# A change to a kernel

A Trainium2 kernel in Tile for eight cores. Each change is traced through the code before it is run; then its result is given, and at the end why.

## The inputs

From the reference program:

~~~python
D_MODEL = 1024
BATCH = 1
SEQ = 1024
DEPTH = 2
N_EVEN = (DEPTH + 1) // 2
N_ODD = DEPTH // 2
ALPHA = (2.0 * DEPTH) ** 0.25
BETA = (8.0 * DEPTH) ** -0.25
LN_EPS = 1e-5
CONV_DIM = D_MODEL // 2
CONV_WIDTH = 31
SGU_DIM = D_MODEL // 2
SGU_GROUPS = 4
SGU_GROUP_DIM = SGU_DIM // SGU_GROUPS
CHUNK = 128
AB_IN = 2 * CONV_DIM + 2 * SGU_DIM
AB_MIX = CONV_DIM + SGU_DIM
RWKV_HEAD = 64
RWKV_HEADS = D_MODEL // RWKV_HEAD
DECAY_LORA = 64
AAA_LORA = 64
GATE_LORA = 128
GN_EPS = 64e-5
FFN_HIDDEN = -(-8 * D_MODEL // (3 * 256)) * 256
kernel_name = 'hybrid_conv_sgu_rwkv7_deepnorm'
~~~

The reference program's inputs, by name, type and shape, before any split over the cores:

~~~text
x: bfloat16 [1, 1024, 1024]
ab_w_in: bfloat16 [1, 1024, 2048]
ab_b_in: bfloat16 [1, 2048]
conv_w: bfloat16 [1, 31, 1, 512]
conv_b: bfloat16 [1, 512]
conv_norm_g: bfloat16 [1, 512]
conv_norm_b: bfloat16 [1, 512]
sgu_norm_g: bfloat16 [1, 512]
sgu_norm_b: bfloat16 [1, 512]
sgu_w: bfloat16 [1, 4, 128, 128]
sgu_b: bfloat16 [1, 4, 128]
ab_w_out: bfloat16 [1, 1024, 1024]
ab_b_out: bfloat16 [1, 1024]
rwkv_mu: bfloat16 [1, 6, 1024]
rwkv_w_rkv: bfloat16 [1, 3, 1024, 1024]
rwkv_w0: bfloat16 [1, 1024]
rwkv_w_w1: bfloat16 [1, 1024, 64]
rwkv_w_w2: bfloat16 [1, 64, 1024]
rwkv_a0: bfloat16 [1, 1024]
rwkv_a_w1: bfloat16 [1, 1024, 64]
rwkv_a_w2: bfloat16 [1, 64, 1024]
rwkv_g_w1: bfloat16 [1, 1024, 128]
rwkv_g_w2: bfloat16 [1, 128, 1024]
rwkv_k_k: bfloat16 [1, 1024]
rwkv_k_a: bfloat16 [1, 1024]
rwkv_r_k: bfloat16 [1, 16, 64]
rwkv_ln_g: bfloat16 [1, 1024]
rwkv_ln_b: bfloat16 [1, 1024]
rwkv_w_out: bfloat16 [1, 1024, 1024]
ffn_w_in: bfloat16 [2, 1024, 5632]
ffn_w_out: bfloat16 [2, 2816, 1024]
ln_mix_g: bfloat16 [2, 1024]
ln_mix_b: bfloat16 [2, 1024]
ln_ffn_g: bfloat16 [2, 1024]
ln_ffn_b: bfloat16 [2, 1024]
~~~

## The kernel

This version passes the check below.

~~~python
import math
from contextlib import ExitStack
import ml_dtypes
import numpy as np
import concourse.bass as bass
from concourse import mybir
from concourse.kernels.custom_comms.mesh import tile_mesh_allgather_device, tile_mesh_alltoall_device
from concourse.libnrt import PhysicalAddress, get_dma_mask_from_physical, logical_to_physical_core_id
BF = mybir.dt.bfloat16
F32 = mybir.dt.float32
ACT = mybir.ActivationFunctionType
OP = mybir.AluOpType
AX = mybir.AxisListType
P = 128
D = 1024
KT = 8
FH = 2816
NHT = FH // P
ALPHA = 4.0 ** 0.25
LN_EPS = 1e-5
GN_EPS = 64e-5
DEC = math.exp(-0.5)
GROUPS = [list(range(8))]
_TAP = None
def input_shard_spec():
    return {}
def _consts():
    p = np.arange(P)
    cols = []
    off = {}
    def add(name, a):
        a = np.asarray(a, np.float32).reshape(P, -1)
        off[name] = (sum(c.shape[1] for c in cols), a.shape[1])
        cols.append(a)
    add("ident", np.eye(P))
    add("alphaI", ALPHA * np.eye(P))
    add("bones", (p[:, None] // 64 == p[None, :] // 64))
    add("hmask", (p[:, None] // 64 == np.arange(2)[None, :]))
    s = p % 64
    t = np.arange(64)
    strict = (s[:, None] < t[None, :]).astype(np.float32)
    incl = (s[:, None] <= t[None, :]).astype(np.float32)
    add("scmask", np.stack([incl, strict, incl], 1))
    add("cent", np.eye(P) - (p[:, None] // 64 == p[None, :] // 64) / 64.0)
    lv = []
    for C in (1, 2, 4, 8, 16, 32):
        tt = (p % 64)[:, None]
        ss = np.array([c for c in range(64) if (c // C) % 2 == 0])[None, :]
        lv.append((tt // (2 * C) == ss // (2 * C)) & ((tt // C) % 2 == 1))
    add("lvl", np.stack(lv, 1))
    add("lvlT0", -(((p % 64)[:, None] + 1) == (2 * np.arange(32) + 1)[None, :]).astype(np.float32))
    add("triU", (p[:, None] // 64 == p[None, :] // 64) & (p[:, None] <= p[None, :]))
    add("id64", (p % 64)[:, None] == t[None, :])
    add("ones", np.ones((P, P)))
    return np.concatenate(cols, 1).astype(ml_dtypes.bfloat16), off
def bc(ap, axis, n):
    a = ap.unsqueeze(axis)
    shape = list(a.shape)
    shape[axis] = n
    return a.to_broadcast(shape)
def kernel(tc, ins, outs):
    with ExitStack() as es:
        _kernel(tc, ins, outs, es)
def _kernel(tc, ins, outs, es):
    nc = tc.nc
    V, A, G, T, S = nc.vector, nc.scalar, nc.gpsimd, nc.tensor, nc.sync
    def tap(name, ap):
        if _TAP is not None:
            _TAP(nc, name, ap)
    cst = es.enter_context(tc.sbuf_pool(name="cst", bufs=1))
    wp = es.enter_context(tc.sbuf_pool(name="wp", bufs=8))
    ac = es.enter_context(tc.sbuf_pool(name="ac", bufs=1))
    sm = es.enter_context(tc.sbuf_pool(name="sm", bufs=4))
    ps = es.enter_context(tc.psum_pool(name="ps", bufs=5))
    l0s = ExitStack()
    l0 = l0s.enter_context(tc.sbuf_pool(name="l0", bufs=1))
    def bank(name, dt=F32):
        return ps.tile([P, 512 if dt == F32 else 1024], dt, tag="b", name=name)
    def fbank(name, dt=F32):
        return ps.tile([P, 512 if dt == F32 else 1024], dt, tag="f", name=name, bufs=3)
    def keep_warm(src, n, after):
        b = fbank("warm")
        with tc.issue_after(after.ins):
            for i in range(n):
                mm(b[:], ident, src, True, True)
    def mm(out, lhsT, rhs, start, stop):
        return T.matmul(out, lhsT, rhs, start=start, stop=stop, skip_group_check=True)
    x_in = ins["x"]
    carr, coff = _consts()
    cdram = nc.inline_tensor(carr, name="consts")
    fdram = nc.inline_tensor(
        np.repeat((np.arange(8) > 0).astype(np.float32)[:, None], P, 1), name="flags"
    )
    def chunk():
        return wp.tile([P, 4096], BF, tag="w", name="wch")
    def load_rows(w, n, c0=0, c1=None):
        K = w.shape[0] // P
        per = 4096 // n
        wr = w.rearrange("(k p) n -> p k n", p=P)
        out = []
        for k0 in list(range(0, K, per))[c0:c1]:
            kn = min(per, K - k0)
            c = chunk()
            cv = c[:, 0 : kn * n].rearrange("p (k n) -> p k n", n=n)
            S.dma_start(out=cv, in_=wr[:, k0 : k0 + kn, :])
            for j in range(kn):
                out.append(cv[:, j, :])
        return out
    def load_ffn_in(i, g0=0, g1=FH // 256):
        wr = ins["ffn_w_in"][i].rearrange("(k p) n -> p k n", p=P)
        out = []
        for g in range(g0, g1):
            c = chunk()
            cv = c[:].rearrange("p (u k n) -> p u k n", u=2, n=256)
            S.dma_start(out=cv[:, 0], in_=wr[:, :, g * 256 : (g + 1) * 256])
            S.dma_start(out=cv[:, 1], in_=wr[:, :, FH + g * 256 : FH + (g + 1) * 256])
            out.append(cv)
        return out
    cs = cst.tile([P, carr.shape[1]], BF, name="cs")
    S.dma_start(out=cs[:], in_=cdram[:, :])
    def C(name):
        o, n = coff[name]
        return cs[:, o : o + n]
    ident = C("ident")
    alphaI = C("alphaI")
    ones = C("ones")
    prow1 = l0.tile([124, P], BF, name="prow1")
    A.dma_start(out=prow1[:], in_=ins["conv_w"][0, :, 0, :].rearrange("k (m p) -> (k m) p", p=P))
    abr = ins["ab_w_in"][0].rearrange("(k p) n -> p k n", p=P)
    def load_ab(half, c, between=lambda: None):
        ch = chunk()
        cv = ch[:].rearrange("p (k n) -> p k n", n=1024)
        for k in range(0, 4, 2):
            S.dma_start(out=cv[:, k : k + 2, :], in_=abr[:, 4 * c + k : 4 * c + k + 2, half * 1024 : half * 1024 + 1024])
            between()
        return [cv[:, k, :] for k in range(4)]
    wabA = load_ab(0, 0)
    pid = nc.partition_id()
    prv = (pid + 7) % 8
    xt = l0.tile([P, D], BF, name="xt")
    S.dma_start(out=xt[:], in_=x_in[0, bass.ds(pid * P, P), :])
    xh = l0.tile([32, D], BF, name="xh")
    S.dma_start(out=xh[:], in_=x_in[0, bass.ds(prv * P + 96, 32), :])
    prow0 = l0.tile([16, P], BF, name="prow0")
    A.dma_start(out=prow0[:], in_=ins["ab_b_in"].rearrange("a b -> (a b)").rearrange("(m p) -> m p", p=P))
    flag = cst.tile([P, 1], F32, name="flag")
    G.dma_start(out=flag[:], in_=fdram[bass.ds(pid, 1), :].rearrange("a p -> p a"))
    rows = l0.tile([1, 512 + 512 + 1024 + 512], BF, name="rows")
    sgw = l0.tile([P, 4, P], BF, name="sgw")
    pcol = {"ab_b_in": (0, 0)}
    pt = {}
    def tposed(name, src, n):
        b = bank("b_" + name, BF)
        T.transpose(b[:, 0:n], src, ident[0:n, 0:n])
        o = cst.tile([P, n], F32, name=name)
        V.tensor_copy(o[:], b[:, 0:n])
        return o
    def PC(nm, j, n=1):
        which, r0 = pcol[nm]
        return pt[which][:, r0 + j : r0 + j + n]
    sng = l0.tile([P, 2, 512], BF, name="sng")
    def prow(idx, names):
        t = l0.tile([P, P], BF, name=f"prow{idx}x")
        r, loads = 0, []
        for nm in names:
            src = ins[nm]
            src = src.rearrange("a b c -> (a b c)") if len(src.shape) == 3 else src.rearrange("a b -> (a b)")
            n = src.shape[0] // P
            loads.append(lambda o=t[r : r + n, :], s=src.rearrange("(m p) -> m p", p=P): S.dma_start(out=o, in_=s))
            pcol[nm] = (idx, r)
            r += n
        return t, r, loads
    small = [
        lambda: S.dma_start(out=rows[0:1, 0:512], in_=ins["ab_b_in"][0:1, 1536:2048]),
        lambda: S.dma_start(out=rows[0:1, 512:1024], in_=ins["conv_b"][0:1, :]),
        lambda: S.dma_start(out=sgw[:], in_=ins["sgu_w"][0].rearrange("g t s -> t g s")),
        lambda: S.dma_start(out=rows[0:1, 2048:2560], in_=ins["sgu_b"].rearrange("a g t -> a (g t)")),
        lambda: S.dma_start(out=sng[:, 0, :], in_=ins["sgu_norm_g"][0:1, :].to_broadcast([P, 512])),
        lambda: S.dma_start(out=sng[:, 1, :], in_=ins["sgu_norm_b"][0:1, :].to_broadcast([P, 512])),
    ]
    prow2, n2, p2 = prow(1, ("conv_norm_g", "conv_norm_b", "ln_mix_g", "ln_mix_b", "ln_ffn_g", "ln_ffn_b"))
    small += p2
    small.append(lambda: S.dma_start(out=rows[0:1, 1024:2048], in_=ins["ab_b_out"][0:1, :]))
    def rest(n=1):
        for _ in range(n):
            if small:
                small.pop(0)()
    wabA += load_ab(0, 1, rest)
    wabU = load_ab(1, 0, rest) + load_ab(1, 1, rest)
    rest()
    wabo = load_rows(ins["ab_w_out"][0], D, 0, 1)
    rest(3)
    wabo += load_rows(ins["ab_w_out"][0], D, 1, 2)
    rest(2)
    wi0 = load_ffn_in(0, 0, 1)
    rest(2)
    wi0 += load_ffn_in(0, 1)
    wo0 = load_rows(ins["ffn_w_out"][0], D)
    prow3, n3, p3 = prow(2, ("rwkv_mu", "rwkv_k_k", "rwkv_k_a", "rwkv_r_k", "rwkv_ln_g", "rwkv_ln_b"))
    w1 = cst.tile([P, KT, 256], BF, name="w1")
    w2 = cst.tile([65, 2, D], BF, name="w2")
    gw2 = cst.tile([P, D], BF, name="gw2")
    for f in p3:
        f()
    S.dma_start(out=w1[:, :, 0:64], in_=ins["rwkv_w_w1"][0].rearrange("(k p) n -> p k n", p=P))
    S.dma_start(out=w1[:, :, 64:128], in_=ins["rwkv_a_w1"][0].rearrange("(k p) n -> p k n", p=P))
    S.dma_start(out=w1[:, :, 128:256], in_=ins["rwkv_g_w1"][0].rearrange("(k p) n -> p k n", p=P))
    S.dma_start(out=w2[0:64, 0, :], in_=ins["rwkv_w_w2"][0])
    S.dma_start(out=w2[0:64, 1, :], in_=ins["rwkv_a_w2"][0])
    S.dma_start(out=w2[64:65, 0, :], in_=ins["rwkv_w0"][0:1, :])
    S.dma_start(out=w2[64:65, 1, :], in_=ins["rwkv_a0"][0:1, :])
    xT = l0.tile([P, KT, 160], BF, name="xT0")
    cwT = tposed("cwT", prow1[:], 124)
    wb = fbank("warm")
    for i in range(7):
        mm(wb[:], ident, cs[:, 0:512], True, True)
    bx = [bank("bx0", BF), bank("bx1", BF)]
    for k in range(KT):
        T.transpose(bx[k // 4][:, (k % 4) * P : (k % 4 + 1) * P], xt[:, k * P : (k + 1) * P], ident)
    bh = bank("bh", BF)
    for k in range(KT):
        T.transpose(bh[:, k * 32 : (k + 1) * 32], xh[:, k * P : (k + 1) * P], ident[0:32, 0:32])
    dum = cst.tile([P, 1], F32, name="dum")
    dum2 = cst.tile([P, 1], F32, name="dum2")
    V.memset(dum[:], 1.0)
    def preload(f):
        return A.activation(dum2[:], dum[:], f)
    preload(ACT.Gelu_apprx_tanh)
    for h in range(2):
        (V.tensor_copy if h == 0 else A.copy)(
            xT[:, 4 * h : 4 * h + 4, 32:160], bx[h][:, 0:512].rearrange("p (k t) -> p k t", t=P))
    V.tensor_copy(xT[:, :, 0:32], bh[:, 0:256].rearrange("p (k t) -> p k t", t=32))
    pt[0] = tposed("p0", prow0[:], 16)
    hb = cst.tile([P, 4], F32, name="hb")
    V.tensor_scalar(hb[:], PC("ab_b_in", 4, 4), 0.5, None, OP.mult)
    nhalf = cst.tile([P, 1], F32, name="nhalf")
    V.memset(nhalf[:], -0.5)
    geps = cst.tile([P, 1], F32, name="geps")
    V.memset(geps[:], GN_EPS)
    def ln_stats(pieces):
        st = sm.tile([P, 6 * len(pieces)], F32, tag="st", name="st")
        for i, pc in enumerate(pieces):
            V.bn_stats(st[:, 6 * i : 6 * i + 6], pc)
        mv = sm.tile([P, 2], F32, tag="mv", name="mv")
        V.bn_aggr(mv[:], st[:])
        rs = sm.tile([P, 1], F32, tag="rs", name="rs")
        ve = sm.tile([P, 1], F32, tag="ve", name="ve")
        V.tensor_scalar(ve[:], mv[:, 1:2], LN_EPS, None, OP.add)
        G.tensor_tensor(rs[:], ve[:], nhalf[:], OP.pow)
        return mv, rs
    def ln_full(po, gname, layer, nm):
        mv, rs = ln_stats([po[0][:], po[1][:]])
        nb = sm.tile([P, 1], F32, tag="nb", name="nb")
        V.scalar_tensor_tensor(nb[:], mv[:, 0:1], -1.0, rs[:], OP.mult, OP.mult)
        xhat = ac.tile([P, D], BF, tag="xhat", name="xhat" + nm)
        for c in range(2):
            cc = slice(c * 256, c * 256 + 256)
            V.tensor_scalar(xhat[:, cc], po[0][:, cc], mv[:, 0:1], rs[:], OP.subtract, OP.mult)
            A.activation(xhat[:, 512 + c * 256 : 768 + c * 256], po[1][:, cc], ACT.Identity, bias=nb[:], scale=rs[:])
        return xhat
    def ln_transpose(xhat, gname, layer, nm):
        xTn = ac.tile([P, KT, P], BF, tag="xTs", bufs=2, name="xT" + nm)
        for ks in ((0, 1), (2, 3, 4), (5, 6, 7)):
            b = bank("bl", BF)
            for j, k in enumerate(ks):
                T.transpose(b[:, j * P : (j + 1) * P], xhat[:, k * P : (k + 1) * P], ident)
            for j, k in enumerate(ks):
                src = b[:, j * P : (j + 1) * P]
                g, bb = PC(gname + "_g", layer * 8 + k), PC(gname + "_b", layer * 8 + k)
                if k < 5:
                    V.tensor_scalar(xTn[:, k, :], src, g, bb, OP.mult, OP.add)
                else:
                    A.activation(xTn[:, k, :], src, ACT.Identity, bias=bb, scale=g)
        return xTn
    last_mm = [None]
    def out_proj(po, aT_, w, K, xTn, off=0, bias=None, order=None):
        order = order or list(range(K))
        split = K - 4
        def residual(n, start):
            for k in range(4 * n, 4 * n + 4):
                last_mm[0] = mm(po[n][:, (k % 4) * P : (k % 4 + 1) * P], xTn[:, k, off : off + P], alphaI,
                                start and k % 4 == 0, (not start) and k % 4 == 3)
        early = K == KT
        if early:
            for n in range(2):
                residual(n, True)
                if bias is not None:
                    mm(po[n][:], ones[0:1, :], bias[0:1, n * 512 : (n + 1) * 512], False, False)
        for i, k in enumerate(order[:split]):
            for n in range(2):
                mm(po[n][:], aT_[:, k, :], w[k][:, n * 512 : (n + 1) * 512], i == 0 and not early, False)
        for n in range(2):
            for i, k in enumerate(order[split:]):
                last_mm[0] = mm(po[n][:], aT_[:, k, :], w[k][:, n * 512 : (n + 1) * 512], False, early and i == 3)
            if not early:
                residual(n, False)
    def ffn(i, xTn, wi, wo):
        hT = ac.tile([P, NHT, P], BF, tag="hT", name=f"hT{i}")
        for g in range(FH // 256):
            b = bank("bf")
            for u in range(2):
                for m in range(2):
                    o = b[:, (u * 2 + m) * P : (u * 2 + m + 1) * P]
                    for k in range(KT):
                        mm(o, wi[g][:, u, k, m * P : (m + 1) * P], xTn[:, k, :], k == 0, k == KT - 1)
            sg = sm.tile([P, 256], BF, tag="sg", name="sg")
            A.activation(sg[:], b[:, 0:256], ACT.Silu)
            V.tensor_tensor(hT[:, 2 * g : 2 * g + 2, :].rearrange("p a t -> p (a t)"), sg[:], b[:, 256:512], OP.mult)
        po = [bank("bo0"), bank("bo1")]
        out_proj(po, hT, wo, NHT, xTn)
        return po, hT
    pa = [bank(f"pa{i}") for i in range(3)]
    pu = bank("pu")
    pv = bank("pv")
    for k in range(KT):
        for i in range(8):
            mm(pa[i // 3][:, (i % 3) * 160 : (i % 3) * 160 + 160], wabA[k][:, i * P : (i + 1) * P],
               xT[:, k, :], k == 0 and i % 3 == 0, k == KT - 1)
    yT = l0.tile([P, 4, 160], BF, name="yT")
    for m in range(4):
        th = sm.tile([P, 160], BF, tag="th", name="th")
        i = 4 + m
        A.activation(th[:], pa[i // 3][:, (i % 3) * 160 : (i % 3) * 160 + 160], ACT.Tanh, bias=hb[:, m : m + 1], scale=0.5)
        av = sm.tile([P, 160], BF, tag="av", name="av")
        V.tensor_scalar(av[:], pa[m // 3][:, (m % 3) * 160 : (m % 3) * 160 + 160], PC("ab_b_in", m), 0.5, OP.add, OP.mult)
        V.scalar_tensor_tensor(yT[:, m, :], th[:], 1.0, av[:], OP.add, OP.mult)
        V.tensor_scalar(yT[:, m, 0:32], yT[:, m, 0:32], flag[:], None, OP.mult)
    diag = l0.tile([P, 4, 31, P], BF, name="diag")
    for m in range(4):
        for k in range(31):
            sc = cwT[:, k * 4 + m : k * 4 + m + 1]
            if k % 2 == 0:
                V.tensor_scalar(diag[:, m, k, :], ident, sc, None, OP.mult)
            elif k % 4 == 1:
                A.activation(diag[:, m, k, :], ident, ACT.Copy, scale=sc)
            else:
                G.tensor_scalar(diag[:, m, k, :], ident, sc, None, OP.mult)
    for k in range(KT):
        mm(pv[:], xT[:, k, 32:160], wabU[k][:, 512:1024], k == 0, False)
        for m in range(4):
            mm(pu[:, m * P : (m + 1) * P], wabU[k][:, m * P : (m + 1) * P], xT[:, k, 32:160],
               k == 0 and m == 0, k == KT - 1)
    mm(pv[:], ones[0:1, :], rows[0:1, 0:512], False, True)
    vg = l0.tile([P, 512], F32, name="vg")
    A.activation(vg[:], pv[:], ACT.Gelu_apprx_tanh)
    uT = l0.tile([P, 4, P], BF, name="uT")
    for m in range(4):
        A.activation(uT[:, m, :], pu[:, m * P : (m + 1) * P], ACT.Gelu_apprx_tanh, bias=PC("ab_b_in", 8 + m))
    tap("yT", yT[:])
    pc = fbank("pc")
    mm(pc[:], ones[0:1, :], rows[0:1, 512:1024], True, False)
    for m in range(4):
        for k in range(31):
            lcv = mm(pc[:, m * P : (m + 1) * P], yT[:, m, 2 + k : 130 + k], diag[:, m, k, :], False, k == 30)
    for g in range(4):
        G.affine_select(sgw[:, g, :], sgw[:, g, :], pattern=[[-1, P]], compare_op=OP.is_ge,
                        fill=0.0, base=0, channel_multiplier=1)
    bw = fbank("bw", BF)
    for g in range(4):
        T.transpose(bw[:, g * P : (g + 1) * P], sgw[:, g, :], ident)
    sgT = l0.tile([P, 4, P], BF, name="sgT")
    V.tensor_copy(sgT[:], bw[:, 0:512].rearrange("p (g t) -> p g t", t=P))
    mv, rs = ln_stats([vg[:]])
    vn = l0.tile([P, 512], BF, name="vn")
    V.tensor_scalar(vn[:], vg[:], mv[:, 0:1], rs[:], OP.subtract, OP.mult)
    V.tensor_tensor(vn[:], vn[:], sng[:, 0, :], OP.mult)
    V.tensor_tensor(vn[:], vn[:], sng[:, 1, :], OP.add)
    psv = fbank("psv")
    for g in range(4):
        mm(psv[:, g * P : (g + 1) * P], vn[:, g * P : (g + 1) * P], sgT[:, g, :], g == 0, False)
    for g in range(4):
        mm(psv[:, g * P : (g + 1) * P], ones[0:1, :], rows[0:1, 2048 + g * P : 2048 + (g + 1) * P], False, g == 3)
    mixT = l0.tile([P, KT, P], BF, name="mixT")
    V.tensor_tensor(mixT[:, 4:8, :].rearrange("p a t -> p (a t)"), psv[:], uT[:].rearrange("p a t -> p (a t)"), OP.mult)
    pt[1] = tposed("p2", prow2[0:n2, :], n2)
    tc.keep_in_program_order(preload(ACT.Silu))
    mv, rs = ln_stats([pc[:]])
    yn = l0.tile([P, 512], BF, name="yn")
    V.tensor_scalar(yn[:], pc[:], mv[:, 0:1], rs[:], OP.subtract, OP.mult)
    by = fbank("by", BF)
    for m in range(4):
        T.transpose(by[:, m * P : (m + 1) * P], yn[:, m * P : (m + 1) * P], ident)
    for m in range(4):
        A.activation(mixT[:, m, :], by[:, m * P : (m + 1) * P], ACT.Silu, bias=PC("conv_norm_b", m), scale=PC("conv_norm_g", m))
    tap("mixT", mixT[:])
    po = [bank("bo0"), bank("bo1")]
    out_proj(po, mixT, wabo, KT, xT, 32, rows[0:1, 1024:2048], [4, 5, 6, 7, 0, 1, 2, 3])
    keep_warm(mixT[:, 0:4, :], 9, last_mm[0])
    xhat = ln_full(po, "ln_mix", 0, "a")
    xT1 = ln_transpose(xhat, "ln_mix", 0, "a")
    tap("xT1", xT1[:])
    pt[2] = tposed("p3", prow3[0:n3, :], n3)
    w1m = cst.tile([P, KT, 256], BF, name="w1m")
    for k in range(KT):
        for (c0, c1, mi) in ((0, 64, 1), (64, 128, 4), (128, 256, 5)):
            G.tensor_scalar(w1m[:, k, c0:c1], w1[:, k, c0:c1], PC("rwkv_mu", mi * 8 + k), None, OP.mult)
    rk2 = cst.tile([P, KT, P], BF, name="rk2")
    for k in range(KT):
        G.tensor_scalar(rk2[:, k, :], C("bones"), PC("rwkv_r_k", k), None, OP.mult)
    oka = cst.tile([P, KT], F32, name="oka")
    lnb = cst.tile([P, 1], F32, name="lnb")
    G.memset(lnb[:], 2.0 ** -64)
    exb = cst.tile([P, 1], F32, name="exb")
    G.memset(exb[:], 16.0 * math.log(2.0))
    G.tensor_scalar(oka[:], PC("rwkv_k_a", 0, 8), -1.0, 1.0, OP.mult, OP.add)
    po, hT0 = ffn(0, xT1, wi0, wo0)
    tc.keep_in_program_order(preload(ACT.Sigmoid))
    xhat = ln_full(po, "ln_ffn", 0, "b")
    l0s.close()
    rw = es.enter_context(tc.sbuf_pool(name="rw", bufs=1, reuse_waits="tile"))
    def t2(nm, shape=None, dt=BF):
        return rw.tile(shape or [P, KT, P], dt, tag="t2", name=nm, bufs=18)
    def t4(nm, shape, dt):
        return rw.tile(shape, dt, tag="t4", name=nm, bufs=5)
    h4 = lambda t, h: t[:, 4 * h : 4 * h + 4, :].rearrange("p a t -> p (a t)")
    id64 = C("id64")
    rec = rw.tile([1, 8, D], BF, tag="big", name="rec")
    keep_warm(hT0[:, 0:4, :], 9, last_mm[0])
    tile_mesh_allgather_device(tc, rec[:], xhat[127:128, :], "R p f -> S p R f", replica_groups=GROUPS)
    xT2 = ln_transpose(xhat, "ln_ffn", 0, "b")
    tap("xT2", xT2[:])
    wk = load_rows(ins["rwkv_w_rkv"][0, 1], D)
    fgb = ac.tile([P, 2, D], BF, name="fgb")
    gate_t = rw.tile([1, 8], BF, name="gate_t")
    gate = S.dma_start(out=gate_t[:], in_=rec[0:1, 0, 0:8])
    with tc.issue_after(gate.ins):
        wr_ = load_rows(ins["rwkv_w_rkv"][0, 0], D)
        wv = load_rows(ins["rwkv_w_rkv"][0, 2], D)
        S.dma_start(out=gw2[:], in_=ins["rwkv_g_w2"][0])
        wro = load_rows(ins["rwkv_w_out"][0], D)
        wi1 = load_ffn_in(1)
        S.dma_start(out=fgb[:, 0, :], in_=ins["ln_ffn_g"][1:2, :].to_broadcast([P, D]))
        S.dma_start(out=fgb[:, 1, :], in_=ins["ln_ffn_b"][1:2, :].to_broadcast([P, D]))
        wo1 = load_rows(ins["ffn_w_out"][1], D)
    Tt = [rw.tile([P, 16, 64], BF, name=f"Tt{L}") for L in range(6)]
    for L in range(6):
        G.memset(Tt[L][:], 0.0)
    ABd = t4("ABd", [P, 16, 2, 64], BF)
    MTb = t4("MTb", [P, 16, 2, 64], BF)
    G.memset(MTb[:], 0.0)
    G.memset(ABd[:], 0.0)
    bl = bank("blora")
    for j in range(2):
        for k in range(KT):
            lw = mm(bl[:, j * P : (j + 1) * P], w1[:, k, j * P : (j + 1) * P], xT2[:, k, :], k == 0 and j == 0, False)
    keep_warm(xT2[:, 0:4, :], 4, lw)
    xx = t2("xx")
    V.tensor_tensor(xx[:, :, 1:P], xT2[:, :, 0 : P - 1], xT2[:, :, 1:P], OP.subtract)
    prw = t2("prow", [P, D])
    prc = V.tensor_copy(prw[0:1, :], rec[0:1, bass.ds(prv, 1), :].rearrange("p a f -> p (a f)"))
    bp = bank("bp")
    for k in range(KT):
        mm(bp[:, k : k + 1], prw[0:1, k * P : (k + 1) * P], ones[0:1, 0:1], k == 0, k == KT - 1)
    pcl = rw.tile([P, KT], F32, name="pcl")
    V.tensor_tensor(pcl[:], bp[:, 0:KT], PC("ln_ffn_g", 0, 8), OP.mult)
    V.tensor_tensor(pcl[:], pcl[:], PC("ln_ffn_b", 0, 8), OP.add)
    V.scalar_tensor_tensor(xx[:, :, 0:1], pcl[:].unsqueeze(2), flag[:], xT2[:, :, 0:1], OP.mult, OP.subtract)
    tap("xx", xx[:])
    xk = t2("xk")
    with tc.issue_after(prc.ins):
        for k in range(KT):
            V.scalar_tensor_tensor(xk[:, k, 1:P], xx[:, k, 1:P], PC("rwkv_mu", 16 + k), xT2[:, k, 1:P], OP.mult, OP.add)
    xr = t2("xr")
    xv = t2("xv")
    for k in range(KT):
        A.activation(xr[:, k, 1:P], xx[:, k, 1:P], ACT.Copy, scale=PC("rwkv_mu", k))
    for k in range(KT):
        G.tensor_scalar(xv[:, k, 1:P], xx[:, k, 1:P], PC("rwkv_mu", 24 + k), None, OP.mult)
    def col0(o, mi):
        t = sm.tile([P, KT, 1], F32, tag="c0", name="c0")
        V.tensor_tensor(t[:], xx[:, :, 0:1], PC("rwkv_mu", mi * 8, 8).unsqueeze(2), OP.mult)
        V.tensor_tensor(o[:, :, 0:1], t[:], xT2[:, :, 0:1], OP.add)
    col0(xk, 2)
    V.tensor_tensor(xr[:, :, 1:P], xr[:, :, 1:P], xT2[:, :, 1:P], OP.add)
    col0(xr, 0)
    G.tensor_tensor(xv[:, :, 1:P], xv[:, :, 1:P], xT2[:, :, 1:P], OP.add)
    col0(xv, 3)
    for j in range(2):
        for k in range(KT):
            mm(bl[:, j * P : (j + 1) * P], w1m[:, k, j * P : (j + 1) * P], xx[:, k, :], False, k == KT - 1)
    l1 = rw.tile([65, 2, P], BF, name="l1")
    V.memset(l1[64:65, :, :], 1.0)
    A.activation(l1[0:64, 0, :], bl[0:64, 0:P], ACT.Tanh)
    A.activation(l1[0:64, 1, :], bl[64:128, 0:P], ACT.Copy)
    gs = rw.tile([P, P], BF, name="gs")
    A.activation(gs[:], bl[:, P : 2 * P], ACT.Sigmoid)
    def project(w, xm, h, evac, bk=bank):
        b = bk("bpj")
        for j in range(4):
            m = 4 * h + j
            for k in range(KT):
                mm(b[:, j * P : (j + 1) * P], w[k][:, m * P : (m + 1) * P], xm[:, k, :], k == 0, k == KT - 1)
        evac(h, b)
    kT = t2("kT")
    kkr = t2("kkr")
    sq = t2("sq")
    rn = t4("rn", [P, KT, P], F32)
    kk = t2("kk")
    aT = t2("aT")
    kam = t2("kam")
    def ev_k(h, b):
        for j in range(4):
            m = 4 * h + j
            V.tensor_scalar(kkr[:, m, :], b[:, j * P : (j + 1) * P], PC("rwkv_k_k", m), None, OP.mult)
        V.tensor_tensor(h4(sq, h), h4(kkr, h), h4(kkr, h), OP.mult)
        A.copy(h4(kT, h), b[:])
    sg_ = t2("sgd", [P, D])
    for n in range(2):
        b = bank("bzw")
        mm(b[:], l1[:, 0, :], w2[:, 0, n * 512 : (n + 1) * 512], True, True)
        A.activation(sg_[:, n * 512 : (n + 1) * 512], b[:], ACT.Sigmoid)
    for h in range(2):
        b = bank("bza")
        for j in range(4):
            m = 4 * h + j
            mm(b[:, j * P : (j + 1) * P], w2[:, 1, m * P : (m + 1) * P], l1[:, 1, :], j == 0, j == 3)
        asig = A.activation(h4(aT, h), b[:], ACT.Sigmoid)
    for m in range(KT):
        G.tensor_scalar(kam[:, m, :], aT[:, m, :], PC("rwkv_k_a", m), oka[:, m : m + 1], OP.mult, OP.add)
    tap("aT", aT[:])
    ep = rw.tile([P, 16, 66], BF, name="ep")
    em = t2("em", [P, 16, 64])
    V.memset(ep[:, :, 0:1], 1.0)
    with tc.issue_after(asig.ins):
        ltab = A.preload_act_table_set("natural_log_exp_and_others")
    with tc.issue_after(ltab.ins):
        for h in range(2):
            b = bank("bcum")
            for j in range(4):
                m = 4 * h + j
                mm(b[:, j * P : (j + 1) * P], sg_[:, m * P : (m + 1) * P], C("triU"), j == 0, j == 3)
            b3 = b[:].rearrange("p (a t) -> p a t", t=64)
            A.activation(em[:, 8 * h : 8 * h + 8, :], b3, ACT.Exp, scale=DEC)
            lex = A.activation(ep[:, 8 * h : 8 * h + 8, 1:65], b3, ACT.Exp, scale=-DEC)
    project(wk, xk, 0, ev_k)
    project(wk, xk, 1, ev_k)
    with tc.issue_after(lex.ins):
        for h in range(2):
            b = bank("bss")
            for j in range(4):
                mm(b[:, j * P : (j + 1) * P], C("bones"), sq[:, 4 * h + j, :], j == 0, j == 3)
            lln = A.activation(h4(rn, h), b[:], ACT.Ln, bias=lnb[:], scale=2.0 ** 32)
    with tc.issue_after(lln.ins):
        for h in range(2):
            lex = A.activation(h4(rn, h), h4(rn, h), ACT.Exp, bias=exb[:], scale=-0.5)
    pM = [bank("pM0"), bank("pM1")]
    pMT = [bank("pMT0"), bank("pMT1")]
    for n in range(2):
        mm(pM[n][:], ident, bc(id64, 1, 8), True, True)
        mm(pMT[n][:], ident, bc(id64, 1, 8), True, True)
    AR = t4("AR", [P, 2, 16, 64], BF)
    aem = t2("aem", [P, 16, 64])
    bt_ = t2("bt_", [P, 16, 64])
    hh = lambda t, h: t[:, 4 * h : 4 * h + 4, :].rearrange("p m (q t) -> p (m q) t", t=64)
    hs_ = lambda h: slice(8 * h, 8 * h + 8)
    for h in range(2):
        u = hs_(h)
        V.tensor_tensor(aem[:, u, :], hh(aT, h), em[:, u, :], OP.mult)
        V.scalar_tensor_tensor(h4(kk, h), h4(rn, h), 1e12, h4(kkr, h), OP.min, OP.mult)
        V.tensor_tensor(AR[:, 0, u, :], hh(kk, h), ep[:, u, 0:64], OP.mult)
        V.tensor_tensor(bt_[:, u, :], hh(kk, h), aem[:, u, :], OP.mult)
    tap("kk", kk[:])
    rT = t2("rT")
    evr = {}
    def ev_r(h, b):
        evr[h] = A.copy(h4(rT, h), b[:])
    project(wr_, xr, 0, ev_r, fbank)
    project(wr_, xr, 1, ev_r, fbank)
    bab = [fbank("bab0"), fbank("bab1")]
    for m in range(KT):
        for par in range(2):
            r0 = par * 64
            for q in range(2):
                mq = 2 * m + q
                mm(bab[par][q * 64 : q * 64 + 64, m * 64 : m * 64 + 64], bt_[r0 : r0 + 64, mq, :], AR[r0 : r0 + 64, 0, mq, :], m == 0, True)
    for par in range(2):
        for q in range(2):
            s = slice(q * 64, q * 64 + 64)
            dst = ABd[s].rearrange("p (m two) c t -> p two m c t", two=2)[:, par, :, q, :]
            src = bab[par][s].rearrange("p (m t) -> p m t", t=64)
            if par == 0:
                A.activation(dst, src, ACT.Copy, scale=-1.0)
            else:
                V.tensor_scalar(dst, src, -1.0, None, OP.mult)
    U0 = t2("U0", [P, 16, 32])
    for par in range(2):
        V.tensor_tensor(U0[:].rearrange("p (m two) t -> p two m t", two=2)[:, par],
                        bab[par][:].rearrange("p (m t two) -> p m t two", two=2, t=32)[:, :, :, 1],
                        bc(C("lvlT0"), 1, 8), OP.mult)
    vT = t2("vT")
    ev_v = lambda h, b: A.copy(h4(vT, h), b[:])
    tap("ABd", ABd[:])
    M = t2("M", [P, 16, 64])
    MT = t2("MT", [P, 16, 64])
    for t in (M, MT):
        G.tensor_copy(t[:], bc(id64, 1, 16))
    for q in range(2):
        s = slice(q * 64, q * 64 + 64)
        G.tensor_copy(MTb[s, :, q, :], bc(id64[s], 1, 16))
    lvl = C("lvl").rearrange("p (a t) -> p a t", t=32)
    def half(ap, L, u):
        c = 1 << L
        if len(ap.shape) == 2:
            return ap.rearrange("p (a two c) -> p a two c", two=2, c=c)[:, :, u, :]
        return ap.rearrange("p h (a two c) -> p h a two c", two=2, c=c)[:, :, :, u, :]
    for L in range(6):
        b = bank("bT")
        for n in range(2):
            for j in range(8):
                h = 8 * n + j
                mm(b[:, h * 32 : h * 32 + 32].rearrange("p (a c) -> p a c", c=1 << L),
                   ABd[:, h, :, :].rearrange("p a t -> p (a t)"), half(M[:, h, :], L, 0), h == 0, True)
            V.tensor_tensor(half(Tt[L][:, hs_(n), :], L, 0),
                            b[:, n * 256 : n * 256 + 256].rearrange("p (h a c) -> p h a c", h=8, c=1 << L),
                            bc(lvl[:, L, :].rearrange("p (a c) -> p a c", c=1 << L), 1, 8), OP.mult)
        for n in range(2 if L < 5 else 0):
            if L == 0:
                mm(half(pM[n][:].rearrange("p (h t) -> p h t", t=64), 0, 0), ident, half(Tt[0][:, hs_(n), :], 0, 0), False, True)
            for j in range(8 if L else 0):
                h = 8 * n + j
                mm(half(pM[n][:, j * 64 : j * 64 + 64], L, 0), MTb[:, h].rearrange("p a t -> p (a t)"),
                   half(Tt[L][:, h, :], L, 0), False, True)
            A.copy(half(M[:, hs_(n), :], L, 0), half(pM[n][:].rearrange("p (h t) -> p h t", t=64), L, 0))
        for n in range(2):
            if L == 0:
                mm(half(pMT[n][:].rearrange("p (h t) -> p h t", t=64), 0, 1), ident, U0[:, hs_(n), :].unsqueeze(3), False, True)
            for j in range(8 if L else 0):
                h = 8 * n + j
                for q in range(2):
                    s = slice(q * 64, q * 64 + 64)
                    mm(half(pMT[n][s, j * 64 : j * 64 + 64], L, 1), Tt[L][s, h, :], half(MT[s, h, :], L, 1), False, True)
            if L < 5:
                A.copy(half(MT[:, hs_(n), :], L, 1),
                       half(pMT[n][:].rearrange("p (h t) -> p h t", t=64), L, 1))
            for q in range(2):
                s = slice(q * 64, q * 64 + 64)
                if L < 5:
                    V.tensor_copy(half(MTb[s, hs_(n), q, :], L, 1), half(MT[s, hs_(n), :], L, 1))
                else:
                    (V.tensor_copy if q == 0 else A.copy)(half(MTb[s, hs_(n), q, :], L, 1),
                                                          half(pMT[n][s].rearrange("p (h t) -> p h t", t=64), L, 1))
        if L == 0:
            project(wv, xv, 0, ev_v, fbank)
            project(wv, xv, 1, ev_v, fbank)
    kme = t2("kme", [P, 16, 64])
    kt_ = t2("kt_", [P, 16, 64])
    for h in range(2):
        u = hs_(h)
        G.tensor_tensor(kme[:, u, :], hh(kam, h), em[:, u, :], OP.mult)
        V.tensor_tensor(kt_[:, u, :], hh(kT, h), kme[:, u, :], OP.mult)
    for h in range(2):
        V.tensor_tensor(AR[:, 1, hs_(h), :], hh(rT, h), ep[:, hs_(h), 1:65], OP.mult)
    X = t4("X", [P, 16, 2, 64], BF)
    et = ep[:, :, 64:65]
    bhh = t2("bhh", [P, 16, 64])
    kh = t2("kh", [P, 16, 64])
    dE = t2("dE", [P, 16, 64])
    G.tensor_tensor(bhh[:], bt_[:], et.to_broadcast([P, 16, 64]), OP.mult)
    G.tensor_tensor(kh[:], kt_[:], et.to_broadcast([P, 16, 64]), OP.mult)
    G.tensor_tensor(dE[:], bc(id64, 1, 16), et.to_broadcast([P, 16, 64]), OP.mult)
    Bh = t2("Bh", [P, 16, 64])
    Kh = t2("Kh", [P, 16, 64])
    def tok_major(src, dst):
        b = fbank("btr", BF)
        for m in range(KT):
            T.transpose(b[:, m * P : (m + 1) * P], src[:, 2 * m : 2 * m + 2, :].rearrange("p a t -> p (a t)"), ident)
        A.copy(dst, b[:].rearrange("p (h i) -> p h i", i=64))
    tok_major(AR[:, 0], X[:, :, 0, :])
    tok_major(bhh, Bh[:])
    SC = rw.tile([P, 16, 3, 64], BF, tag="s8", name="SC")
    scm4 = C("scmask")
    for mp in range(4):
        for par in range(2):
            b = fbank("bsc")
            r0 = par * 64
            for j in range(2):
                m = 2 * mp + j
                for q in range(2):
                    mq = 2 * m + q
                    o = b[q * 64 : q * 64 + 64, j * 192 : j * 192 + 192]
                    mm(o[:, 0:64], bt_[r0 : r0 + 64, mq, :], AR[r0 : r0 + 64, 1, mq, :], j == 0, True)
                    mm(o[:, 64:192], kt_[r0 : r0 + 64, mq, :], AR[r0 : r0 + 64, :, mq, :], False, True)
            sc4 = SC[:, 4 * mp : 4 * mp + 4, :, :].rearrange("p (j two) x t -> p two j (x t)", two=2)[:, par]
            V.tensor_tensor(sc4, b[:, 0:384].rearrange("p (j c) -> p j c", c=192), bc(scm4, 1, 2), OP.mult)
    tap("SC", SC[:])
    tok_major(kh, Kh[:])
    vc = t2("vc", [P, 16, 64])
    for n in range(2):
        b = fbank("bv")
        for j in range(4):
            mm(b[:, j * P : (j + 1) * P], vT[:, 4 * n + j, :], C("cent"), j == 0, True)
        A.copy(vc[:, 8 * n : 8 * n + 8, :].rearrange("p a t -> p (a t)"), b[:])
    for n in range(2):
        b = fbank("bg")
        for j in range(8):
            h = 8 * n + j
            for q in range(2):
                s = slice(q * 64, q * 64 + 64)
                mm(b[s, j * 64 : j * 64 + 64], SC[s, h, 1, :], vc[s, h, :], j == 0, True)
        A.activation(X[:, 8 * n : 8 * n + 8, 1, :], b[:].rearrange("p (h i) -> p h i", i=64), ACT.Copy, scale=-1.0)
    k2 = t2("k2")
    rkp = t2("rkp")
    G.tensor_tensor(k2[:], kT[:], kam[:], OP.mult)
    G.tensor_tensor(rkp[:], rT[:], k2[:], OP.mult)
    gT = t2("gT")
    for h in range(2):
        b = fbank("bgt")
        for j in range(4):
            mm(b[:, j * P : (j + 1) * P], gw2[:, (4 * h + j) * P : (4 * h + j + 1) * P], gs[:], j == 0, True)
        A.copy(h4(gT, h), b[:])
    bon = t2("bon")
    bbn = [fbank("bbn0"), fbank("bbn1")]
    for h in range(2):
        for j in range(4):
            mm(bbn[h][:, j * P : (j + 1) * P], rk2[:, 4 * h + j, :], rkp[:, 4 * h + j, :], j == 0, True)
    G1 = t2("G1")
    G2 = t2("G2")
    for m in range(KT):
        G.tensor_scalar(G1[:, m, :], gT[:, m, :], PC("rwkv_ln_g", m), None, OP.mult)
    for h in range(2):
        V.tensor_tensor(h4(bon, h), bbn[h][:], h4(vT, h), OP.mult)
    for m in range(KT):
        V.scalar_tensor_tensor(G2[:, m, :], bon[:, m, :], PC("rwkv_ln_b", m), gT[:, m, :], OP.add, OP.mult)
    WU = t4("WU", [P, 16, 2, 64], BF)
    A0T, A1 = (lambda t: (t[:, 0:8, :], t[:, 8:16, :]))(t2("A01", [P, 16, 64]))
    B0T, B1T = (lambda t: (t[:, 0:8, :], t[:, 8:16, :]))(t2("B01", [P, 16, 64]))
    QT = t2("QT", [P, KT, 2, 64])
    Q1p = rw.tile([P, KT, 64], BF, name="Q1p")
    pay = t2("pay", [P, KT, 2, 64])
    Yl = t2("Yl", [P, 2, 512])
    recv = rw.tile([P, 8, P], BF, tag="big", name="recv")
    Sall = rw.tile([P, 8, 64], BF, name="Sall")
    Sin = rw.tile([P, 8, 64], BF, name="Sin")
    dE4 = dE[:].rearrange("p (m q) t -> p m q t", q=2)
    AR4 = AR[:, 1].rearrange("p (m q) t -> p m q t", q=2)
    r3 = lambda t: t[:].rearrange("p (m t) -> p m t", t=64)
    qs = [slice(0, 64), slice(64, 128)]
    heads = [(m, par, 2 * m + par, qs[par], slice(m * 64, m * 64 + 64)) for m in range(KT) for par in range(2)]
    G.memset(Sall[:, 0], 0.0)
    with tc.manual_schedule(engines={mybir.EngineType.PE, mybir.EngineType.DVE}):
        bB = [bank("bB0"), bank("bB1")]
        for q in range(2):
            for m, par, h, o, cc in heads:
                mm(bB[q][o, cc], Kh[qs[q], h, :], vc[qs[q], h, :], m == 0, False)
        for c in range(4):
            b = fbank("bwu")
            for j in range(4):
                h = 4 * c + j
                mm(b[:, j * P : (j + 1) * P], MTb[:, h].rearrange("p a t -> p (a t)"), X[:, h, :, :].rearrange("p a t -> p (a t)"), j == 0, True)
            (V.tensor_copy if c % 2 else A.copy)(WU[:, 4 * c : 4 * c + 4, :, :].rearrange("p h a t -> p (h a t)"), b[:])
        bA = [fbank("bA0"), fbank("bA1")]
        for q in range(2):
            s = qs[q]
            for m, par, h, o, cc in heads:
                if q == 0:
                    mm(bA[q][o, cc], Bh[s, h, :], WU[s, h, 0, :], m == 0, True)
                else:
                    mm(bA[q][o, cc], WU[s, h, 0, :], Bh[s, h, :], m == 0, True)
                mm(bB[q][o, cc], Bh[s, h, :], WU[s, h, 1, :], False, True)
            V.tensor_tensor((A0T if q == 0 else A1), dE4[:, :, q, :], r3(bA[q]), OP.subtract)
            A.copy((B0T if q == 0 else B1T), r3(bB[q]))
        bAt, bBt = bank("bAt"), bank("bBt")
        for m, par, h, o, cc in heads:
            mm(bAt[o, cc], A0T[o, m, :], A1[o, m, :], m == 0, True)
        for m, par, h, o, cc in heads:
            mm(bBt[o, cc], A1[o, m, :], B0T[o, m, :], m == 0, True)
        A.copy(pay[:, :, 0, :], r3(bAt))
        V.tensor_tensor(pay[:, :, 1, :], B1T, r3(bBt), OP.add)
        tile_mesh_alltoall_device(tc, recv[:], pay[:].rearrange("p m a t -> p m (a t)"), replica_groups=GROUPS)
        bQ = [fbank("bQ0"), fbank("bQ1")]
        for q in range(2):
            for m, par, h, o, cc in heads:
                mm(bQ[q][o, cc], WU[qs[q], h, 0, :], SC[qs[q], h, 0, :], m == 0, True)
            V.tensor_tensor(QT[:, :, q, :], AR4[:, :, q, :], r3(bQ[q]), OP.subtract)
        def local_out(par):
            bY = bank("bYl")
            for m in range(KT):
                h, cc = 2 * m + par, slice(m * 64, m * 64 + 64)
                for s in qs:
                    mm(bY[s, cc], SC[s, h, 0, :], WU[s, h, 1, :], m == 0, False)
                    mm(bY[s, cc], SC[s, h, 2, :], vc[s, h, :], False, True)
            return A.copy(Yl[:, par, :], bY[:])
        def q1_prop():
            bQt = fbank("bQt")
            for m, par, h, o, cc in heads:
                mm(bQt[o, cc], A0T[o, m, :], QT[o, m, 1, :], m == 0, True)
            A.copy(Q1p[:], r3(bQt))
        pY = [None, None]
        def out_acc(par):
            pY[par] = bank(f"pY{par}")
            mm(pY[par][:], ident, Yl[:, par, :], True, False)
            for m in range(KT):
                mm(pY[par][64:128, m * 64 : m * 64 + 64], QT[qs[par], m, 1, :], B0T[qs[par], m, :], False, False)
        local_out(0)
        V.tensor_copy(Sall[:, 1], recv[:, 0, 64:128])
        between = {1: q1_prop, 2: lambda: local_out(1), 4: lambda: out_acc(0), 6: lambda: out_acc(1)}
        for rr in range(1, 7):
            b = fbank("bs")
            for o in qs:
                mm(b[o, 0:64], recv[o, rr, 0:64], Sall[o, rr, :], True, True)
            lsc = V.tensor_tensor(Sall[:, rr + 1], b[:, 0:64], recv[:, rr, 64:128], OP.add)
            if rr in between:
                between[rr]()
        tile_mesh_alltoall_device(tc, Sin[:], Sall[:], replica_groups=GROUPS)
    tap("Sin", Sin[:])
    for par in range(2):
        o = slice(par * 64, par * 64 + 64)
        for m in range(KT):
            cc = slice(m * 64, m * 64 + 64)
            mm(pY[par][0:64, cc], QT[o, m, 0, :], Sin[o, m, :], False, True)
            lqs = mm(pY[par][64:128, cc], Q1p[o, m, :], Sin[o, m, :], False, True)
    keep_warm(gT[:, 0:4, :], 8, lqs)
    ynt = t2("ynt", [P, KT, 2, 64])
    rsg = rw.tile([P, 2, 8], F32, name="rsg")
    for par in range(2):
        y3 = pY[par][:].rearrange("p (m i) -> p m i", i=64)
        ysq = sm.tile([P, 8, 64], F32, tag="ysq", bufs=2, name="ysq")
        A.activation(ysq[:], y3, ACT.Square)
        ss = sm.tile([P, 8], F32, tag="ss", name="ss")
        V.tensor_reduce(ss[:], ysq[:], AX.X, OP.add)
        A.activation(rsg[:, par, :], ss[:], ACT.Sqrt, bias=geps[:], scale=1.0 / 64)
        V.reciprocal(rsg[:, par, :], rsg[:, par, :])
    for par in range(2):
        y3 = pY[par][:].rearrange("p (m i) -> p m i", i=64)
        V.tensor_tensor(ynt[:, :, par, :], y3, bc(rsg[:, par, :], 2, 64), OP.mult)
    tc.keep_in_program_order(preload(ACT.Silu))
    tap("ynt", ynt[:])
    zT = t2("zT")
    for h in range(2):
        b = bank("bz2", BF)
        for j in range(4):
            m = 4 * h + j
            lz = T.transpose(b[:, j * P : (j + 1) * P], ynt[:, m, :, :].rearrange("p a t -> p (a t)"), ident)
        zf = zT[:, 4 * h : 4 * h + 4, :].rearrange("p a t -> p (a t)")
        V.tensor_tensor(zf, b[:, 0:512], G1[:, 4 * h : 4 * h + 4, :].rearrange("p a t -> p (a t)"), OP.mult)
        V.tensor_tensor(zf, zf, G2[:, 4 * h : 4 * h + 4, :].rearrange("p a t -> p (a t)"), OP.add)
    keep_warm(gT[:, 0:4, :], 3, lz)
    tap("zT", zT[:])
    po = [bank("bo0"), bank("bo1")]
    out_proj(po, zT, wro, KT, xT2)
    keep_warm(zT[:, 0:4, :], 9, last_mm[0])
    xhat = ln_full(po, "ln_mix", 1, "c")
    xT3 = ln_transpose(xhat, "ln_mix", 1, "c")
    tap("xT3", xT3[:])
    po, hT1 = ffn(1, xT3, wi1, wo1)
    mv, rs = ln_stats([po[0][:], po[1][:]])
    nb = sm.tile([P, 1], F32, tag="nb", name="nb")
    xhat = ac.tile([P, D], BF, tag="xhat", name="xhatd")
    fo = ac.tile([P, D], BF, name="fo")
    h0, h1 = slice(0, 512), slice(512, 1024)
    V.scalar_tensor_tensor(xhat[:, h0], po[0][:], mv[:, 0:1], fgb[:, 0, h0], OP.subtract, OP.mult)
    V.scalar_tensor_tensor(nb[:], mv[:, 0:1], -1.0, rs[:], OP.mult, OP.mult)
    V.scalar_tensor_tensor(fo[:, h0], xhat[:, h0], rs[:], fgb[:, 1, h0], OP.mult, OP.add)
    A.activation(xhat[:, h1], po[1][:], ACT.Identity, bias=nb[:], scale=rs[:])
    V.tensor_tensor(fo[:, h1], xhat[:, h1], fgb[:, 0, h1], OP.mult)
    V.tensor_tensor(fo[:, h1], fo[:, h1], fgb[:, 1, h1], OP.add)
    every = rw.tile([P, 2, 7, 512], BF, tag="big", name="every")
    ov = outs[0][0].rearrange("(r p) (h f) -> p h r f", p=P, h=2)
    def phys(logical, node):
        return logical_to_physical_core_id(logical, node, trn_type="TRN2")
    with tc.collective(replica_groups=GROUPS, shared_outs=[every[:]], sems=2) as cc:
        for arm in tc.SwitchCoreId([mybir.EngineType.Pool, mybir.EngineType.SP], n=256):
            rank = arm.logical % 8
            base = arm.logical - rank
            node = arm.node_id_4
            me = [phys(base + r, node) for r in range(8)]
            masks = [get_dma_mask_from_physical(me[r], me[0]) for r in range(8)]
            if rank:
                pa = PhysicalAddress.from_phys(me[0], node_id=node)
                for h in range(2):
                    cc.remote_dma(every[:, h, rank - 1, :], fo[:, h * 512 : (h + 1) * 512], remote_sem=cc.sems[h],
                                  pid=pa.pnc, routing_id=pa.rid, dma_engine_mask=masks[rank])
            else:
                cc.wait_entry_barrier(synchronizes=[every[:]])
                S.dma_start(out=outs[0][0, 0:P, :], in_=fo[:])
                for h in range(2):
                    cc.wait_inc(cc.sems[h], sum(bin(m).count("1") for m in masks[1:]), acquire=[every[:, h]])
                    S.dma_start(out=ov[:, h, 1:8, :], in_=every[:, h])
~~~

## The check

Each version is built for the chip and then run in the instruction-level simulator with its race detector on. The run must end, and the outputs must be finite and agree with the reference within bounds. A version can fail by a data race, a semaphore race, a deadlock, NaN or inf, wrong values, a read of memory that it has not written, or a refusal by the build. The simulator fills memory that was never written with NaN and refuses most reads of bytes that still belong to an earlier tile. Tile gives a tile its slot at its first write; tiles of one tag take their slots in the order in which the code first writes them, while other ready work may be reordered; a deadlock over slots is found when the kernel is built.

## Change 1, to the kernel above

~~~diff
--- before.py
+++ after.py
@@ -93,6 +93,7 @@
     )
     def chunk():
         return wp.tile([P, 4096], BF, tag="w", name="wch")
+    last_dma = [None]
     def load_rows(w, n, c0=0, c1=None):
         K = w.shape[0] // P
         per = 4096 // n
@@ -102,7 +103,7 @@
             kn = min(per, K - k0)
             c = chunk()
             cv = c[:, 0 : kn * n].rearrange("p (k n) -> p k n", n=n)
-            S.dma_start(out=cv, in_=wr[:, k0 : k0 + kn, :])
+            last_dma[0] = S.dma_start(out=cv, in_=wr[:, k0 : k0 + kn, :])
             for j in range(kn):
                 out.append(cv[:, j, :])
         return out
@@ -200,15 +201,16 @@
     w1 = cst.tile([P, KT, 256], BF, name="w1")
     w2 = cst.tile([65, 2, D], BF, name="w2")
     gw2 = cst.tile([P, D], BF, name="gw2")
-    for f in p3:
-        f()
-    S.dma_start(out=w1[:, :, 0:64], in_=ins["rwkv_w_w1"][0].rearrange("(k p) n -> p k n", p=P))
-    S.dma_start(out=w1[:, :, 64:128], in_=ins["rwkv_a_w1"][0].rearrange("(k p) n -> p k n", p=P))
-    S.dma_start(out=w1[:, :, 128:256], in_=ins["rwkv_g_w1"][0].rearrange("(k p) n -> p k n", p=P))
-    S.dma_start(out=w2[0:64, 0, :], in_=ins["rwkv_w_w2"][0])
-    S.dma_start(out=w2[0:64, 1, :], in_=ins["rwkv_a_w2"][0])
-    S.dma_start(out=w2[64:65, 0, :], in_=ins["rwkv_w0"][0:1, :])
-    S.dma_start(out=w2[64:65, 1, :], in_=ins["rwkv_a0"][0:1, :])
+    with tc.issue_after(last_dma[0].ins):
+        for f in p3:
+            f()
+        S.dma_start(out=w1[:, :, 0:64], in_=ins["rwkv_w_w1"][0].rearrange("(k p) n -> p k n", p=P))
+        S.dma_start(out=w1[:, :, 64:128], in_=ins["rwkv_a_w1"][0].rearrange("(k p) n -> p k n", p=P))
+        S.dma_start(out=w1[:, :, 128:256], in_=ins["rwkv_g_w1"][0].rearrange("(k p) n -> p k n", p=P))
+        S.dma_start(out=w2[0:64, 0, :], in_=ins["rwkv_w_w2"][0])
+        S.dma_start(out=w2[0:64, 1, :], in_=ins["rwkv_a_w2"][0])
+        S.dma_start(out=w2[64:65, 0, :], in_=ins["rwkv_w0"][0:1, :])
+        S.dma_start(out=w2[64:65, 1, :], in_=ins["rwkv_a0"][0:1, :])
     xT = l0.tile([P, KT, 160], BF, name="xT0")
     cwT = tposed("cwT", prow1[:], 124)
     wb = fbank("warm")
@@ -356,8 +358,9 @@
         G.affine_select(sgw[:, g, :], sgw[:, g, :], pattern=[[-1, P]], compare_op=OP.is_ge,
                         fill=0.0, base=0, channel_multiplier=1)
     bw = fbank("bw", BF)
-    for g in range(4):
-        T.transpose(bw[:, g * P : (g + 1) * P], sgw[:, g, :], ident)
+    with tc.issue_after(lcv.ins):
+        for g in range(4):
+            T.transpose(bw[:, g * P : (g + 1) * P], sgw[:, g, :], ident)
     sgT = l0.tile([P, 4, P], BF, name="sgT")
     V.tensor_copy(sgT[:], bw[:, 0:512].rearrange("p (g t) -> p g t", t=P))
     mv, rs = ln_stats([vg[:]])
@@ -389,6 +392,7 @@
     xhat = ln_full(po, "ln_mix", 0, "a")
     xT1 = ln_transpose(xhat, "ln_mix", 0, "a")
     tap("xT1", xT1[:])
+    po, hT0 = ffn(0, xT1, wi0, wo0)
     pt[2] = tposed("p3", prow3[0:n3, :], n3)
     w1m = cst.tile([P, KT, 256], BF, name="w1m")
     for k in range(KT):
@@ -403,7 +407,6 @@
     exb = cst.tile([P, 1], F32, name="exb")
     G.memset(exb[:], 16.0 * math.log(2.0))
     G.tensor_scalar(oka[:], PC("rwkv_k_a", 0, 8), -1.0, 1.0, OP.mult, OP.add)
-    po, hT0 = ffn(0, xT1, wi0, wo0)
     tc.keep_in_program_order(preload(ACT.Sigmoid))
     xhat = ln_full(po, "ln_ffn", 0, "b")
     l0s.close()
~~~

### Trace

1. The diff, hunk by hunk.
 - A new list `last_dma = [None]`, Python only.
 - `load_rows` stores the handle of each `S.dma_start`. The transfer, chunk and slot are unchanged (tag "w", 8 slots).
 - The three p3 loads into `prow3`, and seven loads into `w1` and `w2`, move under `tc.issue_after(last_dma[0].ins)`.
 - The four `sgw` transposes into `bw` (tag "f", 3 slots) move under `tc.issue_after(lcv.ins)`.
 - `po, hT0 = ffn(0, xT1, wi0, wo0)` moves ahead of `pt[2] = tposed("p3", ...)`, `w1m`, `rk2`, `lnb`, `exb` and `oka`. This alters the order of tag "b" (5 slots).

2. Which DMA does `last_dma[0]` hold at the `with`? The last earlier call is `wo0 = load_rows(ins["ffn_w_out"][0], D)`. K = 2816/128 = 22 and per = 4096/1024 = 4, so k0 = 0, 4, 8, 12, 16, 20: six chunks, the last with kn = 2. `load_ffn_in` and `load_ab` do not touch the list. The handle is therefore chunk six of `wo0`, never None. `.ins` on a DMA handle is the attribute that `gate.ins` takes from the same call.

3. Chunk numbering on tag "w": wabA 1-2, wabU 3-4, wabo 5-6 (one chunk per call, since K = 8), wi0 7-17, wo0 18-23. With 8 slots, chunk 23 takes the slot of chunk 15, which is wi0 group 8. Its DMA must wait for group 8's matmuls inside `ffn(0)`. The new edge thus holds all p3, `w1` and `w2` loads until most of that FFN has run.

4. Does anything that FFN group 8 needs come from those held loads? Group 8 needs `xT1`, which needs `ln_transpose(xhat, "ln_mix", 0, "a")`, which reads `PC("ln_mix_g")` and `PC("ln_mix_b")`. These lie in `pcol` index 1, that is `pt[1]`, made from `prow2`. The p2 loads sit in `small`. The pops count 4 (two per load for wabU) plus 2 for the second half of wabA, then 1, 3, 2 and 2: 14 against 6 + 6 + 1 = 13 entries. All p2 loads are traced outside the block. The mixer reads `rows`, `sgw`, `sng`, `cwT` and `pt[0]`, none of them held. `w1`, `w2` and `prow3` are first read after the FFN. No cycle through data.

5. The PSUM order could still close one. Had `b_p3` stayed ahead of the FFN banks, its first write would have waited on p3, p3 on chunk 23, and chunk 23 on `bf` banks queued behind `b_p3` on tag "b". The diff traces `ffn` first. Tag "b" now runs: three `bl`, eleven `bf`, `bo0`, `bo1`, `b_p3`, then the `bl` tiles of the next `ln_transpose`.
 With five slots, `b_p3` follows `bo1` and takes the slot five places back, that of `bf` group 8 (bf8, bf9, bf10, bo0, bo1, b_p3). That slot is released by group 8's Silu and multiply, which depend on nothing held. The following `bl` tiles take bf9, bf10 and a third slot freed by the copy in `tposed` or by `ln_full`. The cycle does not form.

6. Reads of `pt[2]` and its followers: `PC("rwkv_mu", ...)` in `w1m`, `PC("rwkv_r_k")` in `rk2` and `PC("rwkv_k_a")` in `oka` stand after `tposed` in the new text too. `ffn` calls no `PC`. So `pt[2]` exists as a Python key before use, and its bytes are written by the `V.tensor_copy` in `tposed`.

7. Is `po` disturbed? Between the moved `ffn` and `ln_full(po, "ln_ffn", 0, "b")` the code assigns `pt[2]`, `w1m`, `rk2`, `oka`, `lnb` and `exb` only. `po` and `last_mm[0]` still hold the FFN's values for `ln_full` and `keep_warm`. The moved lines use cst tiles and no sm tags, so the rotation of `st`, `mv`, `rs` and `sg` is as before.

8. Lifetime of `prow3`: it lies in `l0`, closed after `ln_full`. Its reader, the p3 transpose, is traced before `l0s.close()`. The pool `rw` has `reuse_waits="tile"`, so a tile laid over `prow3` waits for that transpose. Could `rec` or `gate_t` lie there and block the loads in turn? The loads wait on chunk 23 and the transpose on the loads; neither waits on the allgather. The chain runs one way.

9. Queue heads. On SP, the held loads precede the `gate` DMA in text and become ready around FFN group 8, whereas `gate` needs the allgather of `xhat`. Even with some `w1` load behind `gate`, could GpSimd's `w1m` stand ahead of collective work and block it? That needs `w1m` emitted before the load it reads; the scheduler emits a consumer after its producer, so a single emitted order has no backward edge. All eight cores run this part alike, so the peers add no cycle. `w1m` may delay the `pow` in `ln_stats` on Pool, which costs time only.

10. The transposes under `issue_after(lcv.ins)`: `lcv` is the last conv matmul, m = 3, k = 30, on TensorE, and `T.transpose` is on the same engine. The conv reads `yT`, `diag` and `rows`; none descends from `sgT`. Tag "f": warm, pc, bw in three slots, then `psv` on warm's slot and `by` on a slot freed by then. `bw` needs no release from `psv` or `by`, so the edge is forward. `bw` and `pc` are different banks, so the `first_mm` bank clear described on the Trainium skill's PSUM page cannot touch the conv's sums.

11. The edges are NoSync and add order only on the block's engine; do they replace a data wait? The transposes still read `sgw` after `affine_select`, and `V.tensor_copy(sgT...)` after the transposes. The w1 and w2 readers keep their tracked dependencies. No wait is removed by any hunk. `preload(ACT.Sigmoid)` still stands after the FFN's Silu calls in text. No new tile is added, so space is unchanged.

12. Forecast. The riskiest new access is the p3 load chain hanging behind chunk 23, itself dependent on FFN group 8. It is closed by the moved line `po, hT0 = ffn(0, xT1, wi0, wo0)`, which puts every `bf` bank ahead of `b_p3`. No race, stale read or cycle was found; what remains is scheduler behaviour the lines do not show.

Verdict before the run: it passes the check (chance of passing: 91 in 100).

### Result

The version passed the check.

## Why change 1 passed

A near version deadlocked:

~~~text
concourse.bass_interp.DeadlockException: Deadlock detected!
Tile wch_188 (needed by I-189, InstDMACopy from kernel.py::116) is waiting for a slot of tag 'w' of pool 'wp' (bufs=8); all of that tag's slots are held by wch_163, wch_167, wch_170, wch_173, wch_176, wch_179, wch_182, wch_185.
If the tiles on a line above must be live at the same time, raise bufs= for their tag or give some of them another tag.
Core 0, ins I-192, InstDMACopy from kernel.py::116 deadlocked waiting for instruction I-189, InstDMACopy from kernel.py::116 to start in instruction I-192
[cut]
~~~

From that version to this one:

~~~diff
--- before.py
+++ after.py
@@ -393,4 +393,5 @@
     xT1 = ln_transpose(xhat, "ln_mix", 0, "a")
     tap("xT1", xT1[:])
+    po, hT0 = ffn(0, xT1, wi0, wo0)
     pt[2] = tposed("p3", prow3[0:n3, :], n3)
     w1m = cst.tile([P, KT, 256], BF, name="w1m")
@@ -407,5 +408,4 @@
     G.memset(exb[:], 16.0 * math.log(2.0))
     G.tensor_scalar(oka[:], PC("rwkv_k_a", 0, 8), -1.0, 1.0, OP.mult, OP.add)
-    po, hT0 = ffn(0, xT1, wi0, wo0)
     tc.keep_in_program_order(preload(ACT.Sigmoid))
     xhat = ln_full(po, "ln_ffn", 0, "b")
~~~

The change could most easily have broken on tag "b" of `ps`. The new `tc.issue_after(last_dma[0].ins)` holds the `prow3` loads behind the last chunk of `wo0`, and that chunk needs slots of tag "w" which only the FFN's matmuls free. `po, hT0 = ffn(0, xT1, wi0, wo0)`, now written before `pt[2] = tposed("p3", ...)`, puts all eleven `bf` banks ahead of `b_p3`, so the FFN needs nothing that is held.

The near version differs only in that line's place. There `b_p3` came first on the tag. Its transpose needed `prow3`, `prow3` needed the last `wo0` chunk, that chunk stood behind the `wi0` chunks, and these waited for the FFN, whose banks stood behind `b_p3`.

The message fits: eight chunks hold tag "w" and `wch_188` waits. By the steps in the tile numbers (one of 4, where a single small load falls between, then 3 for a tile and two DMAs), the holders are likely `wi0` groups 0 to 7 and `wch_188` group 8, so not even group 0 had been released.

The rule, as the section on the check gives it: tiles of one tag are first written in code order, so a later tile waits for the earlier ones. The kernel before the change had the old order too, but no edge held its `prow3` loads.

The trace in hindsight. The forecast was right. Step 5 decided it: it names the cycle that the near version met and the moved line that removes it; the slot count there holds (`b_p3` takes the slot of `bf` group 8). Step 3's chunk numbers recount correctly, and step 4's 14 pops against 13 entries agree with the message's single gap of 4.

Step 1 is false in "three p3 loads": `prow(2, ...)` names six inputs, so six loads are held, besides the seven into `w1` and `w2`. Step 7's "The moved lines use cst tiles and no sm tags" is false as worded: the line that the diff moves is the `ffn` call, which takes `sg` tiles from `sm`, and `tposed` takes a bank of tag "b" besides its cst tile. Its conclusion holds, because the lines that `ffn` passes take no `sm` tile. The verdict turns on neither.

Step 9's "the scheduler emits a consumer after its producer" is a guess about the builder. The pass settles that doubt for this program in the simulator; no run on a chip is shown.

To carry over. When `issue_after` hangs loads behind a DMA that waits for a pool slot, check that no tile filled from those loads stands, in code order on its own tag, before the work that must free that slot.
